# A change to a kernel

A Trainium2 kernel in Tile. Each change is traced through the code before it is run; then its result is given, and at the end why.

## The inputs

From the reference program:

~~~python
D_MODEL = 1024
BATCH = 1
SEQ = 128
DEPTH = 2
DEC_BATCH = 1
DEC_SEQ = 512
PAST_LEN = 256
GRID_W = 64
N_BRANCH = 4
H_A = 4
DK_A = 128
DV_A = 128
CONV_W = 5
CHUNK_A = 64
H_B = 4
DK_B = 64
DV_B = 128
H_C = 4
DK_C = 128
DV_C = 128
CHUNK_C = 16
H_D = 8
DH_D = 64
WIN_R = 8
WIN_C = 16
BRANCH_W = H_A * DV_A
GDN_CONV_CH = 2 * H_A * DK_A + H_A * DV_A
Q_BLOCK = 128
ROPE_BASE = 10000.0
D_FF = ((8 * D_MODEL + 3 * 256 - 1) // (3 * 256)) * 256
EPS = 1e-6
MASK_VALUE = -1e30
F_FLOOR = 1e-30
F32 = jnp.float32
IN_SIZES = (H_A * DK_A, H_A * DK_A, H_A * DV_A, H_A * DV_A, 2 * H_A, 2 * H_A,
            H_B * 2 * DK_B, H_B * 2 * DK_B, H_B * DV_B,
            H_C * DK_C, 2 * H_C * DK_C, H_C * DV_C, H_C * DV_C,
            H_D * DH_D, H_D * DH_D, H_D * DH_D,
            N_BRANCH * D_MODEL)
D_IN = sum(IN_SIZES)
kernel_name = 'hybrid_flow_gdn_diff_hgrn2_na_step'
~~~

The reference program's inputs, by name, type and shape:

~~~text
x_prompt: float32 [1, 128, 1024]
x_sample: float32 [1, 512, 1024]
c: float32 [1, 1024]
state_gdn: float32 [1, 2, 2, 4, 128, 128]
cache_diff_k: float32 [1, 2, 4, 256, 128]
cache_diff_v: float32 [1, 2, 4, 256, 128]
state_hgrn: float32 [1, 2, 2, 4, 128, 128]
cache_na_k: float32 [1, 2, 8, 256, 64]
cache_na_v: float32 [1, 2, 8, 256, 64]
c_ctx: float32 [1024]
w_ada: float32 [2, 1024, 6144]
b_ada: float32 [2, 6144]
norm1_g: float32 [2, 1024]
w_in: float32 [2, 1024, 11792]
gdn_conv_w: float32 [2, 1536, 5]
gdn_A_log: float32 [2, 2, 4]
gdn_dt_bias: float32 [2, 2, 4]
gdn_norm_g: float32 [2, 128]
diff_lambda: float32 [2, 4, 64]
diff_norm_g: float32 [2, 128]
hgrn_lb_logits: float32 [2, 2, 512]
hgrn_norm_g: float32 [2, 128]
na_rpb: float32 [2, 8, 15, 31]
w_branch: float32 [2, 4, 512, 1024]
w_out: float32 [2, 1024, 1024]
norm2_g: float32 [2, 1024]
w_ffn_gate: float32 [2, 1024, 2816]
w_ffn_up: float32 [2, 1024, 2816]
w_ffn_down: float32 [2, 2816, 1024]
final_norm_g: float32 [1024]
~~~

## The kernel

This version passes the check below. Parts that the changes do not touch are left out, as marked.

~~~python
import math
from contextlib import ExitStack
import numpy as np
import concourse.bass as bass
import concourse.tile as tile
from concourse import mybir
F32 = mybir.dt.float32
F32R = mybir.dt.float32r
I32 = mybir.dt.int32
ACT = mybir.ActivationFunctionType
ALU = mybir.AluOpType
AX = mybir.AxisListType
PSUM = bass.MemoryType.PSUM
DRAM = bass.MemoryType.DRAM
L, D, TP, TL, T = 2, 1024, 128, 512, 640
HT = T // 2
PAST, DFF, NFF = 256, 2816, 22
EPS = 1e-6
NEG = -1e30
WIN = ((0, 23), (8, 31), (24, 31), (40, 24))
BOFF = (0, 184, 184, 432)
NBIAS = 624
LAM0 = [0.8 - 0.6 * math.exp(-0.3 * l) for l in range(L)]
def sk(ap, off, *dims):
    return bass.AP(tensor=ap.tensor, offset=ap.offset + off, ap=[list(ap.ap[0])] + [list(d) for d in dims])
def bc(ap, n):
    return bass.AP(tensor=ap.tensor, offset=ap.offset, ap=[list(d) for d in ap.ap] + [[0, n]])
def bc1(ap, n):
    d = [list(x) for x in ap.ap]
    return bass.AP(tensor=ap.tensor, offset=ap.offset, ap=[d[0], [0, n]] + d[1:])
class Net:
    def __init__(self, tc, I, O, depth=L, dbg=False):
        self.tc, self.nc, self.I, self.O, self.depth, self.dbg = tc, tc.nc, I, O, depth, dbg
        nc = tc.nc
        self.mm, self.tp = nc.tensor.matmul, nc.tensor.transpose
        self.v, self.a, self.g = nc.vector, nc.scalar, nc.gpsimd
    def S(self, name, w=T, dt=F32):
        t = self.s.tile([128, 648], dt, tag="s", name=name)
        return t[:, :w]
    def Q(self, name, w=128, dt=F32):
        t = self.q.tile([128, 128], dt, tag="q", name=name)
        return t[:, :w]
    def Dt(self, name, dt=F32):
        return self.d.tile([128, 2, T], dt, tag="d", name=name)
    def M(self, name):
        return self.pm.tile([128, 512], F32, tag="m", name=name)
    def G2(self, name):
        return self.pg.tile([128, 2, 512], F32, tag="g", name=name)
    def sm(self, name, n, dt=F32):
        return self.small.tile([128, n], dt, tag=f"{name}", name=name)
    def load_w(self, src, n=1024):
        raw = self.wraw.tile([128, 1024], F32, tag="raw", name="raw")
        self.nc.sync.dma_start(raw[:, :n], src)
        hi = self.whl.tile([128, 1024], F32R, tag="hi", name="whi")
        lo = self.whl.tile([128, 1024], F32R, tag="lo", name="wlo")
        self.a.copy(hi[:, :n], raw[:, :n])
        self.v.tensor_tensor(lo[:, :n], raw[:, :n], hi[:, :n].bitcast(F32), ALU.subtract)
        return hi, lo
    def gemm_fm(self, w, xs, kts, ps, M=128, woff=0, start=True, stop=True):
        mm = self.mm
        hi, lo = w
        nk = len(kts)
        for i, kt in enumerate(kts):
            xh, xl = xs[kt]
            a, b = hi[:, woff + i * M:woff + (i + 1) * M], lo[:, woff + i * M:woff + (i + 1) * M]
            for j in range(2):
                mm(ps[:M, j, :HT], a, xh[:, j * HT:(j + 1) * HT], start=start and i == 0, stop=False)
            for j in range(2):
                mm(ps[:M, j, :HT], a, xl[:, j * HT:(j + 1) * HT], start=False, stop=False)
            for j in range(2):
                mm(ps[:M, j, :HT], b, xh[:, j * HT:(j + 1) * HT], start=False, stop=stop and i == nk - 1)
    def proj(self, l, m):
        w = self.load_w(self.I['win'][l, m])
        ps = self.G2("pin")
        self.gemm_fm(w, self.h, range(8), ps)
        return ps
    def proj_tok(self, l, i):
        ws = [self.load_w(self.I['wtok'][l, i, k]) for k in range(2)]
        pa, pb = self.G2("pta"), self.G2("ptb")
        res = []
        for t in range(5):
            p = pa if t < 4 else pb
            o = p.rearrange("p a (b c) -> p (a b) c", b=2)[:, t % 4, :]
            for k in range(8):
                hi, lo = ws[k // 4]
                c = slice((k % 4) * 256, (k % 4) * 256 + 256)
                xh, xl = self.h[k]
                ts = slice(t * 128, t * 128 + 128)
                self.mm(o, xh[:, ts], hi[:, c], start=k == 0, stop=False)
                self.mm(o, xh[:, ts], lo[:, c], start=False, stop=False)
                self.mm(o, xl[:, ts], hi[:, c], start=False, stop=k == 7)
        return pa.rearrange("p a (b c) -> p (a b) c", b=2), pb.rearrange("p a (b c) -> p (a b) c", b=2)
    def split(self, src, hi, lo):
        self.a.copy(hi, src)
        self.v.tensor_tensor(lo, src, hi.bitcast(F32), ALU.subtract)
    def rsqrt(self, x, n, name):
        v = self.v
        y = self.sm(f"{name}_y", n)
        t = self.sm(f"{name}_t", n)
        i = self.sm(f"{name}_i", n, I32)
        v.tensor_scalar(i, x.bitcast(I32), 1, None, ALU.logical_shift_right)
        v.tensor_scalar(y.bitcast(I32), i, -1, 0x5F3759DF, ALU.mult, ALU.add)
        for _ in range(4):
            v.scalar_tensor_tensor(t, y, -0.5, y, ALU.mult, ALU.mult)
            v.tensor_tensor(t, t, x, ALU.mult)
            v.scalar_tensor_tensor(y, t, 1.5, y, ALU.add, ALU.mult)
        return y
    @staticmethod
    def two(ap):
        return ap.rearrange("p (a b) -> p a b", a=2)
    def rstd_rows(self, xs):
        v, a = self.v, self.a
        acc = None
# ... lines 114 to 120 left out
        ps = self.M("pss")
# ... lines 122 to 133 left out
    def norm_mod(self, xs, gain, shift):
        v, a = self.v, self.a
        pb = self.rstd_rows(xs)
        self.h = []
        for k in range(8):
            t = self.S("xn")
            v.tensor_tensor(self.two(t), self.two(xs[k]), pb[:, :, :HT], ALU.mult)
            h = self.S("h")
            for g, c in ((0, slice(0, TP)), (1, slice(TP, T))):
                a.activation(h[:, c], t[:, c], ACT.Identity, bias=shift[:, k, g:g + 1], scale=gain[:, k, g:g + 1])
            hi = self.hp.tile([128, T], F32R, tag="hh", name="hh")
            lo = self.hp.tile([128, T], F32R, tag="hl", name="hl")
            self.split(h, hi, lo)
            self.h.append((hi, lo))
    def silu_c(self):
        cs = []
        for g in range(2):
            c = self.Dt("cond").rearrange("p a b -> p (a b)")[:, :D]
            self.nc.sync.dma_start(c, self.I['cond'][g])
            th = self.Dt("condt").rearrange("p a b -> p (a b)")[:, :D]
            self.a.activation(th, c, ACT.Tanh, scale=0.5)
            self.v.scalar_tensor_tensor(c, th, 1.0, c, ALU.add, ALU.mult)
            cs.append(c)
        return cs
    def ada(self, l, cs, ms, mod):
        for m in ms:
            raw = self.wraw.tile([128, 1024], F32, tag="raw", name="raw")
            self.nc.sync.dma_start(raw, self.I['wada'][l, m])
            for g in range(2):
                junk = self.Dt("junk").rearrange("p a b -> p (a b)")[:, :D]
                self.v.tensor_tensor_reduce(junk, raw, cs[g], 0.5, 0.0, ALU.mult, ALU.add, mod[:, m, g:g + 1])
        a0, a1 = ms[0], ms[-1] + 1
        self.v.tensor_tensor(mod[:, a0:a1, :], mod[:, a0:a1, :], bc(self.bada[:, l, a0:a1], 2), ALU.add)
    def put_oT(self, oT, kt, ps, cols, scale, view=None):
        hi, lo = oT[kt][:, 0, cols] if view is None else view(oT[kt], 0), oT[kt][:, 1, cols] if view is None else view(oT[kt], 1)
        if scale is None:
            self.a.copy(hi, ps)
            self.v.tensor_tensor(lo, ps, hi.bitcast(F32), ALU.subtract)
        else:
            self.a.activation(hi, ps, ACT.Copy, scale=scale)
            self.v.scalar_tensor_tensor(lo, ps, scale, hi.bitcast(F32), ALU.mult, ALU.subtract)
    def gate_tok(self, l, i):
        pa, pb = self.proj_tok(l, i)
        z = self.Dt("z").rearrange("p a b -> p (a b)").rearrange("p (b c) -> p b c", c=256)
        th = self.Dt("zt").rearrange("p a b -> p (a b)").rearrange("p (b c) -> p b c", c=256)
        for p, o in ((pa[:, :4], slice(0, 4)), (pb[:, 0:1], slice(4, 5))):
            self.a.activation(th[:, o], p, ACT.Tanh, scale=0.5)
            self.v.scalar_tensor_tensor(z[:, o], th[:, o], 1.0, p, ALU.add, ALU.mult)
        return z
    def gated_norm_out(self, o, z, hc, eps, oT, kt, gvec):
        v, a = self.v, self.a
        ss = self.sm("gss", 5)
        sq = self.Q("gsq")
        for t in range(5):
            a.activation(sq, o[:, t * 128:(t + 1) * 128], ACT.Square, accum_out=ss[:, t:t + 1])
        ms = self.sm("gms", 5)
        v.tensor_scalar(ms, ss, 4.0 / 128, 4 * eps, ALU.mult, ALU.add)
        r = self.rsqrt(ms, 5, "grs")
        for t in range(5):
            c = slice(t * 128, (t + 1) * 128)
            v.scalar_tensor_tensor(o[:, c], o[:, c], r[:, t:t + 1], z[:, t, hc * 128:(hc + 1) * 128], ALU.mult, ALU.mult)
        ps, p2 = self.M("goT"), self.M("goT2")
        for t in range(5):
            self.tp(ps[:, t * 128:(t + 1) * 128] if t < 4 else p2[:, :128], o[:, t * 128:(t + 1) * 128], self.ident)
        self.put_oT(oT, kt, ps, slice(0, 512), gvec)
        self.put_oT(oT, kt, p2[:, :128], slice(512, 640), gvec)
    def a_small(self, l):
        v, a, I = self.v, self.a, self.I
        raw = self.wraw.tile([128, 1024], F32, tag="raw", name="raw")
        self.nc.sync.dma_start(raw[:, :128], I['wab'][l])
        w = self.sm("wabh", 128, F32R), self.sm("wabl", 128, F32R)
        self.split(raw[:, :128], *w)
        ps = self.G2("pab")
        self.gemm_fm(w, self.h, range(8), ps, M=16)
        ab = self.S("ab")
        a.copy(self.two(ab[:16]), ps[:16, :, :HT])
        pt = self.M("pabt")
        for t in range(5):
            self.tp(pt[:, t * 16:(t + 1) * 16], ab[:16, t * 128:(t + 1) * 128], self.ident[:16, :16])
        abt = self.sm("abt", 80)
        v.tensor_copy(abt, pt[:, :80])
        abv = abt.rearrange("p (t c) -> p t c", t=5)
        f = lambda n: self.sm(n, 40)
        u, e, w1, r, d = f("a_u"), f("a_e"), f("a_w"), f("a_r"), f("a_d")
        q = lambda t: t.rearrange("p (t c) -> p t c", t=5)
        v.tensor_tensor(q(u), abv[:, :, 0:8], bc1(self.dtb[:, l, :], 5), ALU.add)
        a.activation(e, u, ACT.Abs)
        a.activation(e, e, ACT.Exp, scale=-1.0)
        v.tensor_scalar(w1, e, 1.0, None, ALU.add)
        a.activation(r, w1, ACT.Ln)
        v.tensor_scalar(d, w1, -1.0, 1e-30, ALU.add, ALU.max)
        v.reciprocal(d, d)
        v.tensor_tensor(r, r, e, ALU.mult)
        v.tensor_tensor(r, r, d, ALU.mult)
        v.scalar_tensor_tensor(u, u, 0.0, r, ALU.max, ALU.add)
        g = f("a_g")
        gv = g.rearrange("p (d t h) -> p t d h", d=2, t=5)
        ea = self.sm("a_ea", 8)
        a.activation(ea, self.alog[:, l, :], ACT.Exp)
        v.tensor_scalar(ea, ea, -1.0, None, ALU.mult)
        for dr in range(2):
            v.tensor_tensor(gv[:, :, dr], q(u)[:, :, dr * 4:dr * 4 + 4], bc1(ea[:, dr * 4:dr * 4 + 4], 5), ALU.mult)
        be = f("a_b")
        bv = be.rearrange("p (d t h) -> p t d h", d=2, t=5)
        for dr in range(2):
            a.activation(bv[:, :, dr], abv[:, :, 8 + dr * 4:12 + dr * 4], ACT.Tanh, scale=0.5)
        v.tensor_scalar(be, be, 0.5, 0.5, ALU.mult, ALU.add)
        pe = self.M("peg")
        for i, (m, dr) in enumerate(((self.Ui, 0), (self.Ls, 0), (self.ones, 0), (self.Li, 1), (self.Us, 1), (self.ones, 1))):
            self.mm(pe[:, i * 20:(i + 1) * 20], m, g[:, dr * 20:(dr + 1) * 20], start=True, stop=True)
        eg = self.sm("a_eg", 120)
        a.activation(eg, pe[:, :120], ACT.Exp)
        ng = self.sm("a_ng", 120)
        v.tensor_scalar(ng, eg, -1.0, None, ALU.mult)
        self.g_, self.be, self.eg, self.ng = g, be, eg, ng
    def col(self, t, ty, tile_, h):
        i = ty * 20 + tile_ * 4 + h
        return t[:, i:i + 1]
    def conv_silu(self, l, ch, ps):
        v, a = self.v, self.a
        raw = self.S("craw", 646)
# ... lines 255 to 264 left out
        th = self.S("cth", 642)
        a.activation(th, c, ACT.Tanh, scale=0.5)
        v.scalar_tensor_tensor(c, th, 1.0, c, ALU.add, ALU.mult)
        return c
    def a_head(self, l, h):
        v, a = self.v, self.a
        ss = self.sm("ass", 10)
        sq = self.Q("asq")
        toks = []
        for i in range(3):
            c = self.conv_silu(l, i * 4 + h, self.proj(l, i * 4 + h))
            ps, p2 = self.M("pat"), self.M("pat2")
            for t in range(5):
                o = 0 if t == 0 else 130 + (t - 1) * 128
                self.tp(ps[:, (t - 1) * 128:t * 128] if t else p2[:, :128], c[:, o:o + 128], self.ident)
            tk = self.S("atok")
            if i < 2:
                for t in range(5):
                    src = ps[:, (t - 1) * 128:t * 128] if t else p2[:, :128]
                    a.activation(sq, src, ACT.Square, accum_out=ss[:, i * 5 + t:i * 5 + t + 1])
                ms = self.sm("ams", 5)
                v.tensor_scalar(ms, ss[:, i * 5:i * 5 + 5], 1.0, 4 * EPS, ALU.mult, ALU.add)
                r = self.rsqrt(ms, 5, "ars")
                if i == 0:
                    v.tensor_scalar(r, r, 128.0 ** -0.5, None, ALU.mult)
                v.tensor_tensor(tk[:, 128:].rearrange("p (t c) -> p t c", t=4), ps.rearrange("p (t c) -> p t c", t=4), bc(r[:, 1:5], 128), ALU.mult)
                v.tensor_scalar(tk[:, :128], p2[:, :128], r[:, 0:1], None, ALU.mult)
                ps, p2 = self.M("pab"), self.M("pab2")
                for t in range(5):
                    self.tp(ps[:, (t - 1) * 128:t * 128] if t else p2[:, :128], tk[:, t * 128:t * 128 + 128], self.ident)
                f = self.S("afm")
                a.copy(f[:, 128:], ps)
                v.tensor_copy(f[:, :128], p2[:, :128])
                toks.append((tk, f))
            else:
                a.mul(tk[:, 128:], ps, 0.5)
                v.tensor_scalar(tk[:, :128], p2[:, :128], 0.5, None, ALU.mult)
                toks.append((tk, None))
        (_, qf), (kt, kf), (vt, _) = toks
        return qf, kf, kt, vt
    def a_batch(self, sysm):
# ... lines 306 to 318 left out
        E = self.S("E", 512)
        a.activation(E, pd, ACT.Exp)
        pk, pq = self.M("pKK"), self.M("pQK")
        for j, (_, _, qf, kf) in enumerate(sysm):
# ... lines 323 to 329 left out
        B = self.S("B", 512)
        v.tensor_tensor(B, pk, E, ALU.mult)
        v.tensor_tensor(B, B, bm, ALU.mult)
        AU, AL = self.S("AU", 512), self.S("AL", 512)
# ... lines 334 to 336 left out
        GX = self.Dt("GX").rearrange("p a b -> p (a b)")
        GT = self.Dt("GT").rearrange("p a b -> p (a b)")
        def vw(t, m, off=0, n=512):
            return sk(t, off, [2 * m, n // (2 * m)], [512 + m, 2], [1, m])
        def co(t, m):
            return sk(t, m, [2 * m, 512 // (2 * m)], [512 - m, 2], [1, m])
        def nat(t, m):
            return t.rearrange("p (n h i) -> p n h i", h=2, i=m)
        C = self.S("C", 512)
# ... lines 346 to 351 left out
        for G, src in ((GX, C), (GT, pt)):
# ... lines 353 to 355 left out
        for lv in range(1, 7):
            m = 1 << lv
            C = self.S("C", 512)
# ... lines 359 to 363 left out
            W = self.S("W", 512)
# ... lines 365 to 369 left out
            if lv < 6:
                pt = self.M("pT")
                R = self.S("R", 512)
# ... lines 373 to 380 left out
    def a_latent(self, l, h, qf, kf, kt, vt, o):
        v, a = self.v, self.a
        AU, AL, GX = self.a_batch([(t, h, qf[:, t * 128:t * 128 + 128], kf[:, t * 128:t * 128 + 128]) for t in range(1, 5)])
        vn = [None, None]
        SS = self.Dt("SS")
        for dr in range(2):
            vn[dr] = self.S("vn", 512)
            order = (1, 2, 3, 4) if dr == 0 else (4, 3, 2, 1)
            st = lambda t: SS[:, dr, (t - 1) * 128:t * 128]
            self.nc.sync.dma_start(st(order[0]), self.I['sgdn'][l, dr, h])
            for n, t in enumerate(order):
                c, c5 = slice((t - 1) * 128, t * 128), slice(t * 128, t * 128 + 128)
                px = self.M("pkS")
                self.mm(px[:, :128], kf[:, c5], st(t), start=True, stop=True)
                x = self.Q("xp")
                v.scalar_tensor_tensor(x, px[:, :128], self.col(self.ng, dr * 3, t, h), vt[:, c5], ALU.mult, ALU.add)
                self.mm(px[:, 128:256], GX[:, (1 - dr) * 512 + (t - 1) * 128:(1 - dr) * 512 + t * 128], x, start=True, stop=True)
                v.tensor_scalar(vn[dr][:, c], px[:, 128:256], self.col(self.be, dr, t, h), None, ALU.mult)
                if n < 3:
                    kd = self.Q("kd")
                    a.activation(kd, kt[:, c5], ACT.Copy, scale=self.col(self.eg, dr * 3 + 1, t, h))
                    self.mm(px[:, 256:384], kd, vn[dr][:, c], start=True, stop=True)
                    v.scalar_tensor_tensor(st(order[n + 1]), st(t), self.col(self.eg, dr * 3 + 2, t, h), px[:, 256:384], ALU.mult, ALU.add)
        for t in range(1, 5):
            c, c5 = slice((t - 1) * 128, t * 128), slice(t * 128, t * 128 + 128)
            po = self.M("pao")
            self.mm(po[:, 0:128], AU[:, c], vn[0][:, c], start=True, stop=False)
            self.mm(po[:, 0:128], AL[:, c], vn[1][:, c], start=False, stop=True)
            for dr in range(2):
                self.mm(po[:, 128 + dr * 128:256 + dr * 128], qf[:, c5], SS[:, dr, c], start=True, stop=True)
            w = self.Q("ow")
            a.activation(w, po[:, 128:256], ACT.Copy, scale=self.col(self.eg, 0, t, h))
            v.scalar_tensor_tensor(w, po[:, 256:384], self.col(self.eg, 3, t, h), w, ALU.mult, ALU.add)
            v.tensor_tensor(o[:, c5], w, po[:, 0:128], ALU.add)
    def a_prompt(self, l, sysm):
        v, a = self.v, self.a
        AU, AL, GX = self.a_batch([(0, h, s[0], s[1]) for h, s in enumerate(sysm)])
        for h, (qf, kf, kt, vt, o) in enumerate(sysm):
            c = slice(h * 128, h * 128 + 128)
            vn = [None, None]
            po = self.M("ppo")
            for dr in range(2):
                self.mm(po[:, dr * 128:dr * 128 + 128], GX[:, (1 - dr) * 512 + h * 128:(1 - dr) * 512 + h * 128 + 128], vt, start=True, stop=True)
                vn[dr] = self.Q("pvn")
                v.tensor_scalar(vn[dr], po[:, dr * 128:dr * 128 + 128], self.col(self.be, dr, 0, h), None, ALU.mult)
                kd = self.Q("pkd")
                a.activation(kd, kt, ACT.Copy, scale=self.col(self.eg, dr * 3 + 1, 0, h))
                p2 = self.M("pps")
                self.mm(p2[:, :128], kd, vn[dr], start=True, stop=True)
                sn = self.Q("psn")
                a.copy(sn, p2[:, :128])
                self.nc.sync.dma_start(self.O['sgdn'][l, dr, h], sn)
            self.mm(po[:, 256:384], AU[:, c], vn[0], start=True, stop=False)
            self.mm(po[:, 256:384], AL[:, c], vn[1], start=False, stop=True)
            a.copy(o, po[:, 256:384])
    def mix_a(self, l, oT):
        self.a_small(l)
        keep = []
        os = []
        pa = self.mx.tile([128, 4, 4, 128], F32, tag="apr", name="apr")
        for h in range(4):
            qf, kf, kt, vt = self.a_head(l, h)
            for i, src in enumerate((qf, kf, kt, vt)):
                self.g.tensor_copy(pa[:, i, h], src[:, :128])
            o = self.S("ao")
            self.a_latent(l, h, qf, kf, kt, vt, o)
            os.append(o)
            keep.append((pa[:, 0, h], pa[:, 1, h], pa[:, 2, h], pa[:, 3, h], o[:, :128]))
        self.a_prompt(l, keep)
        for i in range(2):
            z = self.gate_tok(l, i)
            for hc in range(2):
                h = 2 * i + hc
                self.gated_norm_out(os[h], z, hc, EPS, oT, h, self.gng[:, 0, l:l + 1])
    def lam(self, l):
        v, a = self.v, self.a
        p = self.sm("lmp", 128)
        r = self.sm("lmr", 2)
        src = self.dlam[:, l, :].rearrange("p (a b) -> p a b", a=4)
        v.tensor_tensor(p.rearrange("p (a b) -> p a b", a=2), src[:, 0::2, :], src[:, 1::2, :], ALU.mult)
        v.tensor_reduce(r, p.rearrange("p (a b) -> p a b", a=2), AX.X, ALU.add)
        a.activation(r, r, ACT.Exp)
        n = self.sm("lmn", 1)
        v.tensor_tensor(n, r[:, 1:2], r[:, 0:1], ALU.subtract)
        v.tensor_scalar(n, n, -LAM0[l], None, ALU.add)
        return n
# ... lines 467 to 479 left out
    def b_rows(self, q, K, nk, neglam):
# ... lines 481 to 484 left out
        for m in range(2):
            rows = slice(m * 64, m * 64 + 64)
            pss = []
            mx = self.sm("b_mx", 2)
            for i in range(nb):
                ps = self.M("pbs")
                self.mm(ps[:, :w], q[rows, :], K[rows, i * w:(i + 1) * w], start=True, stop=True)
                v.tensor_reduce(mx[:, i:i + 1], ps[:, :w], AX.X, ALU.max)
                pss.append(ps)
            nm = self.sm("b_nm", 1)
            if nb > 1:
                v.tensor_tensor(nm, mx[:, 0:1], mx[:, 1:2], ALU.max)
                v.tensor_scalar(nm, nm, -0.125, None, ALU.mult)
            else:
# ... lines 499 to 514 left out
    def mix_b(self, l, oT):
        v, a, nc = self.v, self.a, self.nc
        neglam = self.lam(l)
        for i in range(2):
# ... lines 519 to 523 left out
            for hc in range(2):
# ... lines 525 to 527 left out
                K = self.Dt("bK").rearrange("p a b -> p (a b)")
                nc.sync.dma_start(K[:, :256], self.I['ckb'][l, h])
                x = self.rope(self.proj(l, 20 + h), K[:, 256:768], K[:, 768:896])
                nc.sync.dma_start(self.O['cdk'][l, h], x[:, :128])
                cv = self.S("bcv", 256)
                nc.sync.dma_start(cv, self.I['cvb'][l, h])
                o = self.S("bo")
                fin = self.sm("b_f", 5)
                for t in range(5):
                    ks = [cv[:, 0:128], cv[:, 128:256]] + [vt[:, j, hc * 128:hc * 128 + 128] for j in range(1, 5)] if t else [vt[:, 0, hc * 128:hc * 128 + 128]]
                    P, rc = self.b_rows(q[:, t * 128:t * 128 + 128], K[:, :768] if t else K[:, 768:896], 768 if t else 128, neglam)
                    n = len(ks)
                    pt, p2 = self.M("pbt"), self.M("pbo")
                    PT = self.Dt("bPT").rearrange("p a b -> p (a b)")
                    for j in range(n):
                        dst = pt[:, j * 128:j * 128 + 128] if j < 4 else p2[:, (j - 4) * 128:(j - 3) * 128]
                        self.tp(dst, P[:, j * 128:j * 128 + 128], self.ident)
                    k4 = min(n, 4) * 128
                    a.copy(PT[:, :k4], pt[:, :k4])
                    if n > 4:
                        v.tensor_copy(PT[:, 512:768], p2[:, :256])
                    po = p2[:, 384:512]
                    for j in range(n):
                        self.mm(po, PT[:, j * 128:j * 128 + 128], ks[j], start=j == 0, stop=j == n - 1)
                    oc = o[:, t * 128:t * 128 + 128]
                    v.tensor_scalar(oc, po, rc[:, 0:1], None, ALU.mult)
                    sq = self.Q("bsq")
                    a.activation(sq, oc, ACT.Square, accum_out=fin[:, t:t + 1])
                ms = self.sm("bms", 5)
                v.tensor_scalar(ms, fin, 1.0 / 128, EPS, ALU.mult, ALU.add)
                r = self.rsqrt(ms, 5, "brs")
                v.tensor_scalar(r, r, 1.0 - LAM0[l], None, ALU.mult)
                v.tensor_tensor(o.rearrange("p (t c) -> p t c", t=5), o.rearrange("p (t c) -> p t c", t=5), bc(r, 128), ALU.mult)
                ps, p2 = self.M("boT"), self.M("boT2")
                for t in range(5):
                    self.tp(ps[:, t * 128:(t + 1) * 128] if t < 4 else p2[:, :128], o[:, t * 128:(t + 1) * 128], self.ident)
                self.put_oT(oT, h, ps, slice(0, 512), self.gng[:, 1, l:l + 1])
                self.put_oT(oT, h, p2[:, :128], slice(512, 640), self.gng[:, 1, l:l + 1])
    def hgrn_bounds(self):
        v, a = self.v, self.a
        lg = self.hlb
        mx, sm, r = (self.sm(n, 8) for n in ("lbm", "lbs", "lbr"))
        pr = self.lbp
        v.tensor_tensor(mx, lg[:, 0], lg[:, 1], ALU.max)
        v.tensor_tensor(pr, lg, bc1(mx, L), ALU.subtract)
        a.activation(pr, pr, ACT.Exp)
        v.tensor_tensor(sm, pr[:, 0], pr[:, 1], ALU.add)
        v.reciprocal(r, sm)
        v.tensor_tensor(pr, pr, bc1(r, L), ALU.mult)
        v.tensor_tensor(mx, pr[:, 0], pr[:, 1], ALU.add)
        v.tensor_tensor(self.lb[:, 1], mx, pr[:, 0], ALU.subtract)
        v.tensor_tensor(self.lb[:, 0], pr[:, 0], pr[:, 0], ALU.subtract)
        v.tensor_scalar(self.lbc, self.lb, -1.0, 1.0, ALU.mult, ALU.add)
    def mix_c(self, l, oT):
        v, a, nc = self.v, self.a, self.nc
        for i in range(2):
            pa, pb = self.proj_tok(l, 4 + i)
            vt = self.Dt("cv").rearrange("p a b -> p (a b)").rearrange("p (b c) -> p b c", c=256)
            a.copy(vt[:, 0:4], pa)
            a.copy(vt[:, 4:5], pb[:, 0:1])
            z = self.gate_tok(l, 6 + i)
            for hc in range(2):
                h = 2 * i + hc
                o = self.c_head(l, h, vt, hc)
                self.gated_norm_out(o, z, hc, 4 * EPS, oT, h, self.gng[:, 2, l:l + 1])
    def c_head(self, l, h, vt, hc):
        v, a, nc = self.v, self.a, self.nc
        f1 = lambda t: t.rearrange("p a b -> p (a b)")
        ps = self.proj(l, 24 + h)
        q = self.S("cq")
        a.activation(self.two(q), ps[:, :, :HT], ACT.Tanh, scale=0.5)
        v.scalar_tensor_tensor(self.two(q), self.two(q), 1.0, ps[:, :, :HT], ALU.add, ALU.mult)
        F, Kk = self.Dt("cF"), self.Dt("cK")
        for dr in range(2):
            ps = self.proj(l, 28 + dr * 4 + h)
# ... lines 603 to 607 left out
        RP, QS = self.Dt("cRP"), self.Dt("cQS")
# ... lines 609 to 612 left out
        AT = self.S("cAT")
# ... lines 614 to 616 left out
        def pairs(Y, Z, put):
            pa, pb = self.M("pca"), self.M("pcb")
            for t in range(5):
                c = slice(t * 128, t * 128 + 128)
                self.mm(pa[:, c] if t < 4 else pb[:, :128], Y[:, c], Z[:, c], start=True, stop=True)
            put(pa.rearrange("p (t c) -> p t c", t=4), a3(AT)[:, 0:4], 4)
            put(pb[:, :128].rearrange("p (t c) -> p t c", t=1), a3(AT)[:, 4:5], 1)
        pairs(ks, q, lambda p, o, n: v.tensor_tensor(o, p, bc1(self.ident, n), ALU.mult))
        for lv in range(7):
# ... lines 626 to 628 left out
            Y, Z = self.S("cY"), self.S("cZ")
# ... lines 630 to 653 left out
        SS = self.Dt("cSS")
        for dr in range(2):
# ... lines 656 to 677 left out
        po, p2 = self.M("pco"), self.M("pco2")
# ... lines 679 to 688 left out
    def mix_d(self, l, oT):
        v, a, nc = self.v, self.a, self.nc
        for hp in range(4):
# ... lines 692 to 696 left out
            for b in range(4):
                a.mul(qv[:, 0:3, b], pv(0, 128, 320)[:, :, b], 0.125)
                a.mul(qv[:, 3:8, b], pv(1, 0, 320)[:, :, b], 0.125)
            ps = self.proj(l, 48 + hp)
            a.copy(self.two(k), ps[:, :, :HT])
            nc.sync.dma_start(self.O['cnk'][l, hp], k[:, :128])
            vf = self.S("dv")
            ps = self.proj(l, 52 + hp)
            a.copy(self.two(vf), ps[:, :, :HT])
            nc.sync.dma_start(self.O['cnv'][l, hp], vf[:, :128])
            ck, cv = self.S("dck", 256), self.S("dcv", 256)
            nc.sync.dma_start(ck, self.I['ckd'][l, hp])
            nc.sync.dma_start(cv, self.I['cvd'][l, hp])
            bias = []
            for hh in range(2):
                b = self.S("dbias", NBIAS)
                nc.sync.dma_start(b, self.I['nab'][l, 2 * hp + hh])
                bias.append(b)
            pv = self.M("pdv")
            self.tp(pv[:, :128], vf[:, :128], self.ident)
            vp = self.Q("dvp")
            a.copy(vp, pv[:, :128])
            po = self.M("pdo")
            o = self.Q("do")
            for hh in range(2):
                r_ = slice(hh * 64, hh * 64 + 64)
                ps = self.M("pds")
                self.mm(ps[:, :128], q[r_, :128], k[r_, :128], start=True, stop=True)
                nm, ss, rc = self.sm("d_nm", 1), self.sm("d_ss", 1), self.sm("d_rc", 1)
                v.tensor_reduce(nm, ps[:, :128], AX.X, ALU.max, negate=True)
                P = self.Q("dP")
                a.activation(P, ps[:, :128], ACT.Exp, bias=nm, accum_out=ss)
                v.reciprocal(rc, ss)
                self.tp(ps[:, 128:256], P, self.ident)
                PT = self.Q("dPT")
                a.copy(PT, ps[:, 128:256])
                self.mm(po[:, hh * 64:hh * 64 + 64], PT, vp[:, r_], start=True, stop=True)
                v.tensor_scalar(o[:, r_], po[:, hh * 64:hh * 64 + 64], rc, None, ALU.mult)
            self.tp(po[:, 128:256], o, self.ident)
            self.put_oT(oT, hp, po[:, 128:256], slice(0, 128), None)
            for b, (k0, wc) in enumerate(WIN):
                nk = 8 * wc
                hn = 4 * wc
                pv = self.M("pdv")
                vw = self.S("dvw", 256)
                vc = self.S("dvc", nk)
# ... lines 743 to 745 left out
                a.copy(vw[:hn], pv[:hn, :256])
                po = self.M("pdo")
                o = self.Q("do")
                for hh in range(2):
                    r_ = slice(hh * 64, hh * 64 + 64)
                    ps = self.M("pds")
                    qa = q[r_, 128 + b * 128:256 + b * 128]
# ... lines 753 to 760 left out
                    P = self.S("dPl", 512)
# ... lines 762 to 767 left out
                    PT = self.S("dPTl", 512)
                    a.copy(PT[:, :256], pt[:, :256])
                    v.tensor_copy(PT[:hn, 256:], pt[:hn, 256:])
                    oc = po[:, hh * 64:hh * 64 + 64]
                    for i in range(2):
                        self.mm(oc, PT[:, i * 128:i * 128 + 128], cv[:, i * 128 + hh * 64:i * 128 + hh * 64 + 64], start=i == 0, stop=False)
                    for i in range(2):
                        self.mm(oc, PT[:hn, 256 + i * 128:384 + i * 128], vw[:hn, i * 128 + hh * 64:i * 128 + hh * 64 + 64], start=False, stop=i == 1)
                    v.tensor_scalar(o[:, r_], oc, rc, None, ALU.mult)
                self.tp(po[:, 128:256], o, self.ident)
                vwf = lambda t, i: t[:, i, 128:].rearrange("p (r c) -> p r c", c=64)[:, :, 16 * b:16 * b + 16]
                self.put_oT(oT, hp, po[:, 128:256].rearrange("p (r c) -> p r c", c=16), None, None, view=vwf)
    def merge(self, l, n, oT, first):
        v, a = self.v, self.a
        xs = [(t[:, 0], t[:, 1]) for t in oT]
        for m in range(8):
            if m % 2 == 0:
                wb = self.load_w(self.I['wbr'][l, n, m // 2])
            ps = self.proj(l, 56 + n * 8 + m)
            th = self.S("mth")
            a.activation(self.two(th), ps[:, :, :HT], ACT.Tanh, scale=0.5)
            pp = self.G2("pbr")
            self.gemm_fm(wb, xs, range(4), pp, woff=(m % 2) * 512)
            if first:
                self.mg[m] = self.xp.tile([128, T], F32, tag="x", name="mrg")
                v.scalar_tensor_tensor(self.two(self.mg[m]), self.two(th), 1.0, pp[:, :, :HT], ALU.add, ALU.mult)
            else:
                v.scalar_tensor_tensor(self.two(th), self.two(th), 1.0, pp[:, :, :HT], ALU.add, ALU.mult)
                v.tensor_tensor(self.mg[m], self.mg[m], th, ALU.add)
    def gated_add(self, x, ps, gate, k):
        v = self.v
        for j, c, g in ((0, slice(0, 128), 0), (0, slice(128, 320), 1), (1, slice(320, 640), 1)):
            p = ps[:, j, c.start - j * HT:c.stop - j * HT]
            v.scalar_tensor_tensor(x[:, c], p, gate[:, k, g:g + 1], x[:, c], ALU.mult, ALU.add)
    def ffn(self, l, xs, gate):
# ... lines 803 to 805 left out
        def up(c):
            for j in chunks[c]:
                ps = self.G2("pg1")
                self.gemm_fm(self.load_w(self.I['wg'][l, j]), self.h, range(8), ps)
                s = self.S("fs")
                a.activation(self.two(s), ps[:, :, :HT], ACT.Tanh, scale=0.5)
                v.scalar_tensor_tensor(self.two(s), self.two(s), 1.0, ps[:, :, :HT], ALU.add, ALU.mult)
                pu = self.G2("pu")
                self.gemm_fm(self.load_w(self.I['wu'][l, j]), self.h, range(8), pu)
                v.tensor_tensor(self.two(s), self.two(s), pu[:, :, :HT], ALU.mult)
                t = self.Dt("fa", F32R)
                hi, lo = t[:, 0], t[:, 1]
                self.split(s, hi, lo)
                acts[j] = (hi, lo)
        def down(c):
            js = chunks[c]
            n = len(js)
            for m in range(8):
                w = self.load_w(self.I['wd'][l, m, :, js[0] * 128:(js[-1] + 1) * 128], n * 128)
                ps = self.G2("pdn")
                self.gemm_fm(w, acts, js, ps)
                self.gated_add(xs[m], ps, gate, m)
        up(0)
        for c in range(1, len(chunks)):
# ... lines 830 to 832 left out
    def build(self):
        tc, nc, I, O = self.tc, self.nc, self.I, self.O
        v, a = self.v, self.a
        with ExitStack() as st:
            P = lambda **k: st.enter_context(tc.tile_pool(**k))
            cp = P(name="const", bufs=1)
            self.small = P(name="small", bufs=2)
            self.wraw = P(name="wraw", bufs=3)
            self.whl = P(name="whl", bufs=3)
            self.hp = P(name="hp", bufs=8)
            self.xp = P(name="xp", bufs=8)
            self.mx = P(name="mx", bufs=1)
            self.q = P(name="q", bufs=12)
            self.s = P(name="s", bufs=12)
            self.d = P(name="d", bufs=8)
            self.dr = P(name="dr", bufs=1, space=DRAM)
            self.pg = P(name="pg", bufs=2, space=PSUM)
            self.pm = P(name="pm", bufs=4, space=PSUM)
            def const(name, shape):
                t = cp.tile([128] + shape, F32, tag=name, name=name)
                src = I[name]
                if len(shape) == 2:
                    src = src.rearrange("p (a b) -> p a b", a=shape[0])
                nc.sync.dma_start(t, src)
                return t
            cst = const("cst", [17, 128])
# ... lines 859 to 864 left out
            self.dtb, self.alog = const("dtb", [L, 8]), const("alog", [L, 8])
            self.gng = const("gng", [3, L])
            self.dlam = const("dlam", [L, 256])
            self.hlb = const("hlb", [L, 8])
            self.lb = cp.tile([128, L, 8], F32, tag="lb", name="lb")
            self.lbc = cp.tile([128, L, 8], F32, tag="lbc", name="lbc")
            self.lbp = cp.tile([128, L, 8], F32, tag="lbp", name="lbp")
            self.hgrn_bounds()
            xd = self.dr.tile([8, 128, T], F32, tag="xd", name="xd")
            cs = self.silu_c()
            mods = []
            for l in range(self.depth):
                mod = cp.tile([128, 48, 2], F32, tag=f"mod{l}", name=f"mod{l}")
                self.ada(l, cs, range(0, 16), mod)
                self.ada(l, cs, range(16, 48), mod)
                mods.append(mod)
            xs = []
            for k in range(8):
                x = self.xp.tile([128, T], F32, tag="x", name="x")
                nc.sync.dma_start(x, I['xT'][k])
                xs.append(x)
            for l in range(self.depth):
                mod = mods[l]
                md = lambda i: mod[:, i * 8:(i + 1) * 8, :]
                self.convw = cp.tile([128, 12, 5], F32, tag="convw", name="convw")
                nc.sync.dma_start(self.convw, I['convw'][l].rearrange("p (a b) -> p a b", a=12))
                A1, A2, G1, G2_ = (cp.tile([128, 8, 2], F32, tag=n, name=n) for n in ("A1", "A2", "G1", "G2"))
                for A, i, gi in ((A1, 1, l), (A2, 4, 2 + l)):
# ... lines 893 to 895 left out
                v.tensor_scalar(G2_, md(5), 0.5, None, ALU.mult)
                if l:
                    for k in range(8):
                        nc.sync.dma_start(xd[k], xs[k])
                self.norm_mod(xs, A1, md(0))
                self.mg = [None] * 8
                first = True
                for n, mix in ((0, self.mix_a), (2, self.mix_c), (1, self.mix_b), (3, self.mix_d)):
                    oT = [self.Dt("oT", F32R) for _ in range(4)]
                    mix(l, oT)
                    if self.dbg:
                        for kt in range(4):
                            t = self.S("dbg")
                            v.tensor_tensor(t, oT[kt][:, 0].bitcast(F32), oT[kt][:, 1].bitcast(F32), ALU.add)
                            nc.sync.dma_start(O['dbg'][l, n, kt], t)
                    self.merge(l, n, oT, first)
                    first = False
                mg = []
                for k in range(8):
                    hi = self.hp.tile([128, T], F32R, tag="hh", name="mh")
                    lo = self.hp.tile([128, T], F32R, tag="hl", name="ml")
                    self.split(self.mg[k], hi, lo)
                    mg.append((hi, lo))
                xs = []
                for m in range(8):
                    x = self.xp.tile([128, T], F32, tag="x", name="x")
                    nc.sync.dma_start(x, xd[m] if l else I['xT'][m])
                    ps = self.G2("pwo")
                    self.gemm_fm(self.load_w(I['wo'][l, m]), mg, range(8), ps)
                    self.gated_add(x, ps, G1, m)
                    xs.append(x)
                self.norm_mod(xs, A2, md(3))
                self.ffn(l, xs, G2_)
            pb = self.rstd_rows(xs)
            for k in range(8):
                t = self.S("yn")
                v.scalar_tensor_tensor(self.two(t), self.two(xs[k]), ng[:, 4, k:k + 1], pb[:, :, :HT], ALU.mult, ALU.mult)
                nc.sync.dma_start(O['yT'][k], t)
def constants():
    i = np.arange(128)
    s, t = i[:, None], i[None, :]
    m = [s == t, np.ones((128, 128), bool), s <= t, s < t, s >= t, s > t]
    for lv in range(7):
        w = 1 << lv
        m.append((s // (2 * w) == t // (2 * w)) & (s // w != t // w))
    m += [s == t] * 4
    cst = np.stack(m, 1).astype(np.float32).reshape(128, -1)
# ... lines 943 to 958 left out
        dr = kr[None] - r[:, None] + 7
# ... lines 960 to 962 left out
def prep(x_prompt, x_sample, c, state_gdn, cache_diff_k, cache_diff_v, state_hgrn, cache_na_k, cache_na_v, c_ctx,
# ... lines 964 to 966 left out
    R = {}
# ... lines 968 to 971 left out
    def tiles(w):
        k, n = w.shape[1] // 128, w.shape[2] // 128
        return w.reshape(L, k, 128, n, 128).transpose(0, 3, 2, 1, 4).reshape(L, n, 128, k * 128)
    o = np.cumsum([0, 512, 512, 512, 512, 8, 8, 512, 512, 512, 512, 1024, 512, 512, 512, 512, 512, 4096])
    cols = lambda i, j=None: w_in[:, :, o[i]:o[(i if j is None else j) + 1]]
# ... lines 977 to 980 left out
    def tok(w):
        return w.reshape(L, 2, 4, 128, 2, 256).transpose(0, 4, 1, 3, 2, 5).reshape(L, 2, 2, 128, 1024)
# ... lines 983 to 1003 left out
OUTS = {'yT': (8, 128, T), 'sgdn': (L, 2, 4, 128, 128), 'cdk': (L, 4, 128, 128), 'cdv': (L, 128, 512),
        'shgrn': (L, 2, 4, 128, 128), 'cnk': (L, 4, 128, 128), 'cnv': (L, 4, 128, 128)}
def finish(r):
    y = r['yT'].reshape(D, T).T
    f = np.ascontiguousarray
    return (f(y[None, :TP]), f(y[None, TP:]), r['sgdn'][None], f(r['cdk'].transpose(0, 1, 3, 2)[None]),
            f(r['cdv'].reshape(L, 128, 4, 128).transpose(0, 2, 1, 3)[None]), r['shgrn'][None],
            f(r['cnk'].reshape(L, 8, 64, 128).transpose(0, 1, 3, 2)[None]),
            f(r['cnv'].reshape(L, 8, 64, 128).transpose(0, 1, 3, 2)[None]))
def kernel(**inputs):
    import concourse.bacc as bacc
    from concourse.bass_utils import run_bass_kernel_spmd
    arrays = prep(**{k: np.asarray(x) for k, x in inputs.items()})
    nc = bacc.Bacc("TRN2", target_bir_lowering=False, num_devices=1)
    I = {k: nc.dram_tensor(f"in_{k}", x.shape, mybir.dt.from_np(x.dtype), kind="ExternalInput").ap() for k, x in arrays.items()}
    O = {k: nc.dram_tensor(f"out_{k}", s, F32, kind="ExternalOutput").ap() for k, s in OUTS.items()}
    with tile.TileContext(nc) as tc:
        Net(tc, I, O).build()
    r = run_bass_kernel_spmd(nc, [{f"in_{k}": x for k, x in arrays.items()}], core_ids=[0])
    return finish({k: r.results[0][f"out_{k}"] for k in OUTS})
~~~

## The check

Each version is built for the chip and then run in the instruction-level simulator with its race detector on. The run must end, and the outputs must be finite and agree with the reference within bounds. A version can fail by a data race, a semaphore race, a deadlock, NaN or inf, wrong values, a read of memory that it has not written, or a refusal by the build. The simulator fills memory that was never written with NaN and refuses most reads of bytes that still belong to an earlier tile. Tile gives a tile its slot at its first write; tiles of one tag take their slots in the order in which the code first writes them, while other ready work may be reordered; a deadlock over slots is found when the kernel is built. The race detector takes semaphore waits and drains, with what follows from them, as order. Queue order serves between TensorE's matmuls and transposes, except in the row-tile case below; on another engine it does not order a compute instruction's write after an earlier compute instruction's read, whatever the distance. It also counts as data races, when nothing orders them, two engines on one PSUM bank and 32-partition quadrant, reads included; two matmuls from different row tiles of one tiling mode into one bank and quadrant; and two Pool instructions in which different Q7 cores both read or both write the same 16 partitions, the cores being counted from each operand's start partition. A wait on an engine's compute instruction covers its earlier compute instructions. Most reads of SBUF or PSUM bytes last written under another tensor's name are refused, padding included.

## Change 1, to the kernel above

~~~diff
--- before.py
+++ after.py
@@ -35,7 +35,10 @@
         self.mm, self.tp = nc.tensor.matmul, nc.tensor.transpose
         self.v, self.a, self.g = nc.vector, nc.scalar, nc.gpsimd
     def S(self, name, w=T, dt=F32):
-        t = self.s.tile([128, 648], dt, tag="s", name=name)
+        if w > 512:
+            t = self.s.tile([128, 648], dt, tag="s", name=name)
+        else:
+            t = self.s5.tile([128, 512], dt, tag="s5", name=name)
         return t[:, :w]
     def Q(self, name, w=128, dt=F32):
         t = self.q.tile([128, 128], dt, tag="q", name=name)
@@ -160,18 +163,18 @@
             raw = self.wraw.tile([128, 1024], F32, tag="raw", name="raw")
             self.nc.sync.dma_start(raw, self.I['wada'][l, m])
             for g in range(2):
-                junk = self.Dt("junk").rearrange("p a b -> p (a b)")[:, :D]
+                junk = self.s5.tile([128, D], mybir.dt.bfloat16, tag="s5", name="junk")
                 self.v.tensor_tensor_reduce(junk, raw, cs[g], 0.5, 0.0, ALU.mult, ALU.add, mod[:, m, g:g + 1])
         a0, a1 = ms[0], ms[-1] + 1
         self.v.tensor_tensor(mod[:, a0:a1, :], mod[:, a0:a1, :], bc(self.bada[:, l, a0:a1], 2), ALU.add)
-    def put_oT(self, oT, kt, ps, cols, scale, view=None):
-        hi, lo = oT[kt][:, 0, cols] if view is None else view(oT[kt], 0), oT[kt][:, 1, cols] if view is None else view(oT[kt], 1)
-        if scale is None:
-            self.a.copy(hi, ps)
-            self.v.tensor_tensor(lo, ps, hi.bitcast(F32), ALU.subtract)
-        else:
-            self.a.activation(hi, ps, ACT.Copy, scale=scale)
-            self.v.scalar_tensor_tensor(lo, ps, scale, hi.bitcast(F32), ALU.mult, ALU.subtract)
+    def put_oT(self, oT, kt, parts, scale):
+        t = self.S("oTs")
+        for ps, c in parts:
+            if scale is None:
+                self.a.copy(t[:, c], ps)
+            else:
+                self.a.activation(t[:, c], ps, ACT.Copy, scale=scale)
+        self.nc.sync.dma_start(oT[kt], t)
     def gate_tok(self, l, i):
         pa, pb = self.proj_tok(l, i)
         z = self.Dt("z").rearrange("p a b -> p (a b)").rearrange("p (b c) -> p b c", c=256)
@@ -195,13 +198,12 @@
         ps, p2 = self.M("goT"), self.M("goT2")
         for t in range(5):
             self.tp(ps[:, t * 128:(t + 1) * 128] if t < 4 else p2[:, :128], o[:, t * 128:(t + 1) * 128], self.ident)
-        self.put_oT(oT, kt, ps, slice(0, 512), gvec)
-        self.put_oT(oT, kt, p2[:, :128], slice(512, 640), gvec)
+        self.put_oT(oT, kt, ((ps, slice(0, 512)), (p2[:, :128], slice(512, 640))), gvec)
     def a_small(self, l):
         v, a, I = self.v, self.a, self.I
         raw = self.wraw.tile([128, 1024], F32, tag="raw", name="raw")
         self.nc.sync.dma_start(raw[:, :128], I['wab'][l])
-        w = self.sm("wabh", 128, F32R), self.sm("wabl", 128, F32R)
+        w = self.Q("wabh", dt=F32R), self.Q("wabl", dt=F32R)
         self.split(raw[:, :128], *w)
         ps = self.G2("pab")
         self.gemm_fm(w, self.h, range(8), ps, M=16)
@@ -210,10 +212,10 @@
         pt = self.M("pabt")
         for t in range(5):
             self.tp(pt[:, t * 16:(t + 1) * 16], ab[:16, t * 128:(t + 1) * 128], self.ident[:16, :16])
-        abt = self.sm("abt", 80)
+        abt = self.Q("abt", 80)
         v.tensor_copy(abt, pt[:, :80])
         abv = abt.rearrange("p (t c) -> p t c", t=5)
-        f = lambda n: self.sm(n, 40)
+        f = lambda n: self.Q(n, 40)
         u, e, w1, r, d = f("a_u"), f("a_e"), f("a_w"), f("a_r"), f("a_d")
         q = lambda t: t.rearrange("p (t c) -> p t c", t=5)
         v.tensor_tensor(q(u), abv[:, :, 0:8], bc1(self.dtb[:, l, :], 5), ALU.add)
@@ -226,14 +228,14 @@
         v.tensor_tensor(r, r, e, ALU.mult)
         v.tensor_tensor(r, r, d, ALU.mult)
         v.scalar_tensor_tensor(u, u, 0.0, r, ALU.max, ALU.add)
-        g = f("a_g")
+        g = self.sm("a_g", 40)
         gv = g.rearrange("p (d t h) -> p t d h", d=2, t=5)
         ea = self.sm("a_ea", 8)
         a.activation(ea, self.alog[:, l, :], ACT.Exp)
         v.tensor_scalar(ea, ea, -1.0, None, ALU.mult)
         for dr in range(2):
             v.tensor_tensor(gv[:, :, dr], q(u)[:, :, dr * 4:dr * 4 + 4], bc1(ea[:, dr * 4:dr * 4 + 4], 5), ALU.mult)
-        be = f("a_b")
+        be = self.sm("a_b", 40)
         bv = be.rearrange("p (d t h) -> p t d h", d=2, t=5)
         for dr in range(2):
             a.activation(bv[:, :, dr], abv[:, :, 8 + dr * 4:12 + dr * 4], ACT.Tanh, scale=0.5)
@@ -437,15 +439,15 @@
         self.a_small(l)
         keep = []
         os = []
-        pa = self.mx.tile([128, 4, 4, 128], F32, tag="apr", name="apr")
+        pa = [self.xp.tile([128, T], F32, tag="x", name="apr").rearrange("p (h c) -> p h c", c=128) for _ in range(4)]
         for h in range(4):
             qf, kf, kt, vt = self.a_head(l, h)
             for i, src in enumerate((qf, kf, kt, vt)):
-                self.g.tensor_copy(pa[:, i, h], src[:, :128])
+                self.g.tensor_copy(pa[i][:, h], src[:, :128])
             o = self.S("ao")
             self.a_latent(l, h, qf, kf, kt, vt, o)
             os.append(o)
-            keep.append((pa[:, 0, h], pa[:, 1, h], pa[:, 2, h], pa[:, 3, h], o[:, :128]))
+            keep.append(tuple(p[:, h] for p in pa) + (o[:, :128],))
         self.a_prompt(l, keep)
         for i in range(2):
             z = self.gate_tok(l, i)
@@ -454,7 +456,7 @@
                 self.gated_norm_out(os[h], z, hc, EPS, oT, h, self.gng[:, 0, l:l + 1])
     def lam(self, l):
         v, a = self.v, self.a
-        p = self.sm("lmp", 128)
+        p = self.Q("lmp")
         r = self.sm("lmr", 2)
         src = self.dlam[:, l, :].rearrange("p (a b) -> p a b", a=4)
         v.tensor_tensor(p.rearrange("p (a b) -> p a b", a=2), src[:, 0::2, :], src[:, 1::2, :], ALU.mult)
@@ -561,8 +563,7 @@
                 ps, p2 = self.M("boT"), self.M("boT2")
                 for t in range(5):
                     self.tp(ps[:, t * 128:(t + 1) * 128] if t < 4 else p2[:, :128], o[:, t * 128:(t + 1) * 128], self.ident)
-                self.put_oT(oT, h, ps, slice(0, 512), self.gng[:, 1, l:l + 1])
-                self.put_oT(oT, h, p2[:, :128], slice(512, 640), self.gng[:, 1, l:l + 1])
+                self.put_oT(oT, h, ((ps, slice(0, 512)), (p2[:, :128], slice(512, 640))), self.gng[:, 1, l:l + 1])
     def hgrn_bounds(self):
         v, a = self.v, self.a
         lg = self.hlb
@@ -733,7 +734,8 @@
                 self.mm(po[:, hh * 64:hh * 64 + 64], PT, vp[:, r_], start=True, stop=True)
                 v.tensor_scalar(o[:, r_], po[:, hh * 64:hh * 64 + 64], rc, None, ALU.mult)
             self.tp(po[:, 128:256], o, self.ident)
-            self.put_oT(oT, hp, po[:, 128:256], slice(0, 128), None)
+            od = self.S("dod")
+            a.copy(od[:, :128], po[:, 128:256])
             for b, (k0, wc) in enumerate(WIN):
                 nk = 8 * wc
                 hn = 4 * wc
@@ -775,11 +777,17 @@
                         self.mm(oc, PT[:hn, 256 + i * 128:384 + i * 128], vw[:hn, i * 128 + hh * 64:i * 128 + hh * 64 + 64], start=False, stop=i == 1)
                     v.tensor_scalar(o[:, r_], oc, rc, None, ALU.mult)
                 self.tp(po[:, 128:256], o, self.ident)
-                vwf = lambda t, i: t[:, i, 128:].rearrange("p (r c) -> p r c", c=64)[:, :, 16 * b:16 * b + 16]
-                self.put_oT(oT, hp, po[:, 128:256].rearrange("p (r c) -> p r c", c=16), None, None, view=vwf)
+                a.copy(od[:, 128:].rearrange("p (r c) -> p r c", c=64)[:, :, 16 * b:16 * b + 16], po[:, 128:256].rearrange("p (r c) -> p r c", c=16))
+            nc.sync.dma_start(oT[hp], od)
     def merge(self, l, n, oT, first):
         v, a = self.v, self.a
-        xs = [(t[:, 0], t[:, 1]) for t in oT]
+        xs = []
+        for kt in range(4):
+            src = self.S("oTl")
+            self.nc.sync.dma_start(src, oT[kt])
+            t = self.mo.tile([128, 2, T], F32R, tag="mo", name="mo")
+            self.split(src, t[:, 0], t[:, 1])
+            xs.append((t[:, 0], t[:, 1]))
         for m in range(8):
             if m % 2 == 0:
                 wb = self.load_w(self.I['wbr'][l, n, m // 2])
@@ -813,7 +821,7 @@
                 pu = self.G2("pu")
                 self.gemm_fm(self.load_w(self.I['wu'][l, j]), self.h, range(8), pu)
                 v.tensor_tensor(self.two(s), self.two(s), pu[:, :, :HT], ALU.mult)
-                t = self.Dt("fa", F32R)
+                t = self.Dt("fa", F32R) if c % 2 else self.mo.tile([128, 2, T], F32R, tag="mo", name="fa")
                 hi, lo = t[:, 0], t[:, 1]
                 self.split(s, hi, lo)
                 acts[j] = (hi, lo)
@@ -837,14 +845,15 @@
             P = lambda **k: st.enter_context(tc.tile_pool(**k))
             cp = P(name="const", bufs=1)
             self.small = P(name="small", bufs=2)
-            self.wraw = P(name="wraw", bufs=3)
+            self.wraw = P(name="wraw", bufs=2)
             self.whl = P(name="whl", bufs=3)
             self.hp = P(name="hp", bufs=8)
             self.xp = P(name="xp", bufs=8)
-            self.mx = P(name="mx", bufs=1)
-            self.q = P(name="q", bufs=12)
-            self.s = P(name="s", bufs=12)
-            self.d = P(name="d", bufs=8)
+            self.mo = P(name="mo", bufs=4)
+            self.s5 = P(name="s5", bufs=10)
+            self.q = P(name="q", bufs=10)
+            self.s = P(name="s", bufs=7)
+            self.d = P(name="d", bufs=6)
             self.dr = P(name="dr", bufs=1, space=DRAM)
             self.pg = P(name="pg", bufs=2, space=PSUM)
             self.pm = P(name="pm", bufs=4, space=PSUM)
@@ -899,17 +908,16 @@
                         nc.sync.dma_start(xd[k], xs[k])
                 self.norm_mod(xs, A1, md(0))
                 self.mg = [None] * 8
-                first = True
+                prev = None
                 for n, mix in ((0, self.mix_a), (2, self.mix_c), (1, self.mix_b), (3, self.mix_d)):
-                    oT = [self.Dt("oT", F32R) for _ in range(4)]
+                    oT = self.dr.tile([4, 128, T], F32, tag=f"oT{n}", name=f"oT{n}")
                     mix(l, oT)
-                    if self.dbg:
-                        for kt in range(4):
-                            t = self.S("dbg")
-                            v.tensor_tensor(t, oT[kt][:, 0].bitcast(F32), oT[kt][:, 1].bitcast(F32), ALU.add)
-                            nc.sync.dma_start(O['dbg'][l, n, kt], t)
-                    self.merge(l, n, oT, first)
-                    first = False
+                    if prev is not None:
+                        self.merge(l, *prev, prev[0] == 0)
+                    prev = (n, oT)
+                self.merge(l, *prev, False)
+                if self.dbg:
+                    nc.sync.dma_start(O['dbg'][l, prev[0]], prev[1])
                 mg = []
                 for k in range(8):
                     hi = self.hp.tile([128, T], F32R, tag="hh", name="mh")
~~~

### Trace

1. The diff, hunk by hunk.
- `S`: widths above 512 keep tag "s" (648 columns); others go to tag "s5" (512 columns).
- `ada`: `junk` becomes bf16 [128, 1024] in "s5".
- `put_oT`: takes parts, fills an "s" tile `oTs`, one DMA into `oT[kt]`.
- `gated_norm_out`, `mix_b`: new call form.
- `a_small`, `lam`: several small tiles move to tag "q".
- `mix_a`: `pa` becomes four "x" tiles.
- `mix_d`: gathers output in `od` ("s"), one DMA per `hp`.
- `merge`: reloads through `oTl` and splits into four "mo" tiles.
- `ffn`: even chunks in "mo", odd in "d".
- Pools: wraw 3 to 2, mx gone, mo 4, s5 10, q 12 to 10, s 12 to 7, d 8 to 6.
- `build`: oT tiles in DRAM, each merge delayed by one mixer.

2. Is `junk` sized and typed legally? 1024 × 2 = 2048 bytes, the same as 512 × 4. It is never read; the accumulator goes to `mod[:, m, g:g + 1]`, which stays F32. The Trainium skill's VectorE page gives fp32 internal compute. The printed operands show no low-precision sum.

3. Does `put_oT` write all that it sends? Parts cover 0..512 and 512..640, so all 640 columns of `oTs` are written before the DMA. ScalarE reads PSUM and writes SBUF, both legal. In `mix_d`, `od[:, :128]` comes from the prompt. Then for b = 0..3 the view of 512 columns as 8 × 64 receives columns 16b..16b+15, together 64 per row. Every column is written before `nc.sync.dma_start(oT[hp], od)`.

4. Who writes oT before `merge` loads it? Heads 0..3 (or hp 0..3) each write one `oT[kt]`. The order between that DMA write and `dma_start(src, oT[kt])` is the framework's tracking of the tile, which adds the semaphore wait. Layer 1 reuses tag `oT0`. No DMA touches PSUM.

5. Is the merge order right? Trip 1: mix n=0, `prev` is None, so no merge. Trip 2: mix n=2, then merge n=0 with first=True, which creates `self.mg`. Trip 3: mix n=1, merge n=2 with False. Trip 4: mix n=3, merge n=1. After the loop, merge n=3 with False. Each branch is added once; `self.h` stays in the hp slots until then.

6. Can "x" run out? Eight slots. xs die after `norm_mod` (layer 1 also copies them to `xd`). `mix_a` takes four; they die with `a_prompt`. The eight `mrg` tiles are first written later, in merge n=0. [128, 640] viewed as 5 × 128 holds h = 0..3. This closes.

7. Tag "q", ten slots. In `a_small`: wabh and wabl die with the gemm; then abt, a_u, a_e, a_w, a_r, a_d are six at most. `g` and `be`, which outlive the function, stay in `small`. Closed.

8. Tags "mo" and "d". Merge holds four mo tiles, dead after its last gemm. The ffn's chunk list is left out, so the split of live chunks is not checked further. For "d", oT formerly took three slots by the last head of a mixer, leaving five; six are now available. In `mix_a`, the printed GX, GT and SS fit in six.

9. wraw at 2: `load_w` frees `raw` once hi and lo are made, so two suffice even for `proj_tok`. Space: s and s5 together are 7 × 2592 + 10 × 2048 = 38624 bytes against 31104, +7520. mo adds 20480. d gives back 10240, mx 8192, wraw 4096, q 1024, and the small tiles about 5 KiB. The total falls slightly, so the build has room.

10. Can "s" with seven slots carry `mix_a`? Lifetimes come first. `o = self.S("ao")` is 640 wide, so tag "s"; `os.append(o)` keeps it until `gated_norm_out`, after all four heads. In `a_head`, `f = self.S("afm")` and `tk = self.S("atok")` are also "s". The return value is `qf, kf, kt, vt`, all used in `a_latent`.
- Head 0, i=0: nothing is held before `craw`.
- Head 1, i=2: ao0 plus qf, kf, kt is four held before `craw`.
- Head 3, i=2: ao0, ao1, ao2, qf, kf, kt is six held. `raw = self.S("craw", 646)` is the seventh.

11. What does the convolution need besides `craw`? It ends with `c` of 642 columns, since slices reach 130 + 384 + 128 = 642, followed by `th = self.S("cth", 642)`. The lines that create `c` are left out. A five-tap sum reads shifted copies of `craw`, so `c` needs a separate buffer while `craw` is alive. Its naming partners `craw` and `cth` both come from `S`. If `c` does too, it is an eighth live "s" tile.

12. Could one of the six be released earlier? kt is read by the `kd` activation, whose product needs vn, which needs x, which reads vt. kf is read against `st(t)` at every trip, and the states after the first depend on vn. qf is read in the `pao` loop after that. vt comes only from this very convolution. The ao tiles wait for `gated_norm_out`; their first 128 columns are even written later by `a_prompt`. None can leave before `c` is written. In the old pool of 12 the eight tiles fitted.

13. Later in head 3: with vt there are seven ("ao" 3, qf, kf, kt, vt). The E, B, C, W, R, AU, AL and vn tiles are 512 wide and sit in "s5", within ten. `ao3` is first written when kf, kt and vt are dead. So seven is exactly the need outside the convolution; only the pair `craw` and `c` exceeds it, and if `c` lay in "d" it would fit.

14. `mix_d`: printed q, k, dv, dod and two `dbias` of 624 are six, within seven. `c_head` and `rope` are partly left out and not judged.

15. Weighing. Addressing, merge order, DRAM hand-over and space all close. The remaining place is tag "s" at head 3, i=2: six held tiles plus `craw` plus the convolution result. With `c` from the same helper, the eighth tile waits for a slot that only its own consumers can free, and the build would find that cycle before any run. The creating line is unseen, so some chance remains that it fits. The forecast is a deadlock over slots.

Verdict before the run: it deadlocks (chance of passing: 36 in 100).

### Result

The version deadlocked.

~~~text
DeadlockException: Deadlock detected!
Tile convw_18025 (needed by I-18026, InstDMACopy from kernel.py::899) is waiting for a slot of tag 'convw' (without tag= or offset=, a tile's tag is its name) of pool 'const' (bufs=1); all of that tag's slots are held by convw_741.
Tile A2_18028 (needed by I-18033, InstTensorScalarPtr from kernel.py::902) is waiting for a slot of tag 'A2' (without tag= or offset=, a tile's tag is its name) of pool 'const' (bufs=1); all of that tag's slots are held by A2_744.
Tile G1_18029 (needed by I-18035, InstTensorScalarPtr from kernel.py::904) is waiting for a slot of tag 'G1' (without tag= or offset=, a tile's tag is its name) of pool 'const' (bufs=1); all of that tag's slots are held by G1_745.
Tile G2_18030 (needed by I-18036, InstTensorScalarPtr from kernel.py::905) is waiting for a slot of tag 'G2' (without tag= or offset=, a tile's tag is its name) of pool 'const' (bufs=1); all of that tag's slots are held by G2_746.
Tile cacc_3110 (needed by I-3111, InstTensorScalarPtr from kernel.py::264) is waiting for a slot of tag 's' of pool 's' (bufs=7); all of that tag's slots are held by afm_2930, afm_3045, ao_1306, ao_1915, ao_2524, atok_3011, craw_3103.
Tile pta_3933 (needed by I-3935, InstMatmult from kernel.py::92) is waiting for a slot of tag 'g' of pool 'pg' (bufs=2); all of that tag's slots are held by pta_3709, ptb_3710.
Tile raw_4289 (needed by I-4290, InstDMACopy from kernel.py::56) is waiting for a slot of tag 'raw' (without tag= or offset=, a tile's tag is its name) of pool 'wraw' (bufs=2); all of that tag's slots are held by raw_4152, raw_4283.
Tile whi_4154 (needed by I-4156, InstTensorCopy from kernel.py::59) is waiting for a slot of tag 'hi' of pool 'whl' (bufs=3); all of that tag's slots are held by whi_3923, whi_3929, whi_4148.
If the tiles on a line above must be live at the same time, raise bufs= for their tag or give some of them another tag.
  line 1028, in kernel: with tile.TileContext(nc) as tc:
~~~

## Trying a fix

Steps 10 to 12 found it: `cacc_3110` is step 11's `c`. The seven holders under bufs=7 are `ao` three times, `afm` twice, `atok_3011` and `craw_3103`. Moving `craw` alone leaves `cacc` plus `cth` as seventh and eighth, so this patch moves both `craw` and `cth` to tag "d".

~~~diff
--- before.py
+++ after.py
@@ -254,5 +254,5 @@
     def conv_silu(self, l, ch, ps):
         v, a = self.v, self.a
-        raw = self.S("craw", 646)
+        raw = self.Dt("craw").rearrange("p a b -> p (a b)")[:, :646]
         for c in ((0, 2), (130, 132), (644, 646)):
             self.g.memset(raw[:, c[0]:c[1]], 0.0)
@@ -265,5 +265,5 @@
         for j in range(1, 5):
             v.scalar_tensor_tensor(c, raw[:, j:j + 642], w[:, ch, j:j + 1], c, ALU.mult, ALU.add)
-        th = self.S("cth", 642)
+        th = self.Dt("cth").rearrange("p a b -> p (a b)")[:, :642]
         a.activation(th, c, ACT.Tanh, scale=0.5)
         v.scalar_tensor_tensor(c, th, 1.0, c, ALU.add, ALU.mult)
~~~

At head 3 the held tiles are six and `cacc` is the seventh; `atok` follows once the transposes have read `cacc`. Tag "d" has six slots, and `craw` and `cth` come when GX, GT and SS of the previous head can leave. No bytes are added. The risk is a second shortage that the first one hid: `c_head`, `rope` and `b_rows` are partly left out and now have seven "s" slots where twelve stood. Chance of passing: 66 in 100.

The patched version passed the check.

The run confirms the fit: no slot cycle is left on any tag, and the outputs agree with the reference; the patched version was not run on a chip. The patch cures the fault for the check and keeps every pool size of the change. It gives up room in tag "d": two 1280-column slots hold 646 and 642 columns. Neither moved line was tested alone. Another place to mend is the `dbg` copy, which no run with `dbg=False` exercises: it now sends only n=3 of each layer.

## Why change 1 failed

The rule that decides the case, that a tile waits until a slot of its own tag is released, comes from the message. Before the change, the twelve slots of `self.s` had room for the eight tiles that are live in the convolution of head 3, i=2. The waits on the other tags, the layer 1 constants among them, are likely consequences of the same cycle, since the run passed once two buffers of the convolution had left tag "s".

On a chip. The build stops while the instructions are being ordered, so no program exists and nothing reaches a chip.

The trace in hindsight. Steps 10 to 12 decided it and hold. Step 11 rested on a left-out line, the creation of `c`; the message settles that doubt. Step 12 is right that kt cannot leave, but its reason is short: the `kd` activation itself reads neither vn nor x. It waits because `kd` takes its tag "q" slot after `x`, in the order of the code, and `x` reads vt. Step 14 and the text of the fix call `rope` partly left out; its whole body is left out.

Step 13 is false in "only the pair `craw` and `c` exceeds it". With `c` in tag "s", the printed `th = self.S("cth", 642)` and `c` are live together as well, so 6 + 2 = 8 even after `craw` is released. The sums of step 9 for s and s5 recount correctly: 38624 against 31104 bytes. The patched version keeps `bufs=7` and the delayed merges, so the pool sizes and the merge order of step 5 hold there; the ffn chunks that step 8 left open also ran.

To carry over. When a change cuts `bufs=` of a shared tag, count at the loop trip where most are live, here the last, the tiles kept from earlier trips, those of the current trip that are still to be read, and the helper's temporaries that are live together, against the new number. When tiles move to another tag, make the same count there.
